# A change to a kernel

A Trainium2 kernel in Tile. Each change is traced through the code before it is run; then its result is given, and at the end why.

## The inputs

From the reference program:

~~~python
D_MODEL = 1024
BATCH = 1
SEQ = 2048
DEPTH = 1
DEC_BATCH = 1
DEC_SEQ = 2048
PAST_LEN = 128
HEAD_DIM = 64
A_HEADS = 8
A_KV_HEADS = 2
A_GROUP = A_HEADS // A_KV_HEADS
B_HEADS = 8
A_WIDTH = A_HEADS * HEAD_DIM
A_KV_WIDTH = A_KV_HEADS * HEAD_DIM
B_WIDTH = B_HEADS * HEAD_DIM
MIX_WIDTH = A_WIDTH + B_WIDTH
WINDOW = 128
A_BLOCK = 128
ROT_DIM = HEAD_DIM // 4
ROPE_THETA = 500000.0
GRID_W = 64
NA_ROWS_MAX = 8
NA_COLS = 16
NA_COL_BLOCK = 16
NA_KEY_COLS = 32
NA_N_COL_BLOCKS = GRID_W // NA_COL_BLOCK
PLE_DIM = 256
EPS = 1e-6
IN_WIDTHS = (A_WIDTH, A_KV_WIDTH, A_KV_WIDTH, A_WIDTH, B_WIDTH, B_WIDTH, B_WIDTH, B_WIDTH)
IN_WIDTH = sum(IN_WIDTHS)
IN_SPLITS = [int(v) for v in np.cumsum(IN_WIDTHS)[:-1]]
kernel_name = 'hymba_style_window_gqa_neighbourhood_encoder'
_drawn_inputs = setup_inputs
def setup_inputs(seed: int = 0) -> dict:
    key = jax.random.key(seed)
    ks = jax.random.split(key, 16)
    f32 = jnp.float32
    nrm = jax.random.normal
    return {
        'x_prompt': nrm(ks[0], (BATCH, SEQ, D_MODEL), f32),
        'x_sample': nrm(ks[1], (DEC_BATCH, DEC_SEQ, D_MODEL), f32),
        'p_prompt': nrm(ks[2], (DEPTH, BATCH, SEQ, PLE_DIM), f32),
        'p_sample': nrm(ks[3], (DEPTH, DEC_BATCH, DEC_SEQ, PLE_DIM), f32),
        'norm_w': 1.0 + 0.02 * nrm(ks[4], (DEPTH, D_MODEL), f32),
        'w_in': nrm(ks[5], (DEPTH, D_MODEL, IN_WIDTH), f32) * D_MODEL ** -0.5,
        'q_norm_a': 1.0 + 0.02 * nrm(ks[6], (DEPTH, HEAD_DIM), f32),
        'k_norm_a': 1.0 + 0.02 * nrm(ks[7], (DEPTH, HEAD_DIM), f32),
        'sink_a': 0.5 * nrm(ks[8], (DEPTH, A_HEADS), f32),
        'q_norm_b': 1.0 + 0.02 * nrm(ks[9], (DEPTH, HEAD_DIM), f32),
        'k_norm_b': 1.0 + 0.02 * nrm(ks[10], (DEPTH, HEAD_DIM), f32),
        'rpb_b': 0.1 * nrm(ks[11], (DEPTH, B_HEADS, 2 * NA_ROWS_MAX - 1, 2 * NA_COLS - 1), f32),
        'w_out': nrm(ks[12], (DEPTH, MIX_WIDTH, D_MODEL), f32) * MIX_WIDTH ** -0.5,
        'w_ple': nrm(ks[13], (DEPTH, PLE_DIM, D_MODEL), f32) * PLE_DIM ** -0.5,
        'w_ple_gate': nrm(ks[14], (DEPTH, D_MODEL, D_MODEL), f32) * D_MODEL ** -0.5,
    }
def setup_inputs(seed=0):
    import zlib
    import numpy as np
    out = dict(_drawn_inputs(seed))
    spreads = {}
    factors = {'norm_w': 8.0,
     'q_norm_a': 8.0,
     'k_norm_a': 8.0,
     'sink_a': 8.0,
     'q_norm_b': 8.0,
     'k_norm_b': 8.0,
     'rpb_b': 8.0,
     'p_prompt': 3.543,
     'p_sample': 3.551,
     'w_ple': 3.537,
     'w_ple_gate': 5.069}
    for name, (base, spread) in spreads.items():
        noise = np.random.default_rng([zlib.crc32(name.encode()), seed]).standard_normal(out[name].shape)
        drawn = base * np.exp(spread * noise) if base else spread * noise
        out[name] = jnp.asarray(drawn.astype(out[name].dtype))
    for name, factor in factors.items():
        out[name] = (out[name] * factor).astype(out[name].dtype)
    return out
~~~

## The kernel

This version passes the check below. Parts that the changes do not touch are left out, as marked.

~~~python
import heapq
from bisect import insort
from contextlib import ExitStack
from functools import partial
import numpy as np
import concourse.bass as bass
import concourse.tile as tile
from concourse import mybir
from concourse.masks import make_identity
F32 = mybir.dt.float32
F32R = mybir.dt.float32r
I32 = mybir.dt.int32
# ... lines 13 to 17 left out
NT = SEQ // 128
KT = DM // 128
HD = 64
NEG = -1.0e30
EPS = 1e-6
# ... lines 23 to 45 left out
PSB = {"pj": 3, "sc": 3, "ms": 2}
SB = 8
NU = 8
class Op:
    __slots__ = ("eng", "dur", "fn", "prio", "take", "wait", "ready", "end", "next", "free", "seq", "both", "late")
# ... lines 51 to 66 left out
class Flow:
    TAIL = {"NOP": 0, "PE": 200, "DVE": 112, "ACT": 127, "POOL": 60, "SP": 0}
# ... lines 69 to 76 left out
    def op(self, eng, dur, fn, deps=(), prio=0.0, take=(), free=(), tail=None, both=None, late=0.0):
        o = Op()
        o.late = late
        o.both = eng == "POOL" if both is None else both
        o.eng, o.dur, o.fn, o.prio = eng, dur, fn, prio
        o.take, o.free = take, free
        o.end, o.ready, o.wait, o.next = None, 0.0, 0, []
        o.seq = self.n
        self.n += 1
        for s in free:
            s.left += 1
        o.wait = 1
        for d in deps:
            if d is None:
                continue
            if d.end is None:
                o.wait += 1
                d.next.append(o)
            else:
                o.ready = max(o.ready, self.seen(d, o))
        self.drop(o)
        if tail is not None:
            o.dur = (dur, tail)
        return o
# ... lines 101 to 108 left out
    def emit(self, o, t):
# ... lines 110 to 114 left out
        else:
            o.end = (t + dur, t + dur + tail)
            self.clock[o.eng] = t + dur
            if o.both:
# ... lines 119 to 139 left out
    def run(self, stop=lambda: False):
        t = self.t
        while not stop():
            again, nxt = False, float("inf")
            for e in self.clock:
# ... lines 145 to 154 left out
                for x, (_, _, o) in enumerate(ripe):
                    at = max((s.when() for s in o.take), default=0.0)
                    at = max([at] + [v for s in o.free for k, v in s.readers.items() if k != e])
                    if o.both:
# ... lines 159 to 170 left out
                    return
                t = self.t = nxt
class Ordered:
    def __init__(self, tc, eng):
        self.tc, self.eng = tc, eng
    def __getattr__(self, name):
        f = getattr(self.eng, name)
        return lambda *a, **k: self.tc.keep_in_program_order(f(*a, **k))
MARGIN = {"NOP": 0, "PE": 300, "DVE": 60, "ACT": 60, "POOL": 60, "SP": 60}
AHEAD = 4000
LATE = 2000.0
CH = 1
KEEP = {"proj": 3, "prep": 2, "sc": 2}
def emit(ctx, tc, io):
    nc = tc.nc
    dram = ctx.enter_context(tc.tile_pool(name="dram", bufs=1, space=bass.MemoryType.DRAM))
    cp = ctx.enter_context(tc.tile_pool(name="const", bufs=1))
    ident = cp.tile([128, 128], F32, tag="ident", name="ident")
    make_identity(nc, ident)
    V, A, G, D = (Ordered(tc, e) for e in (nc.vector, nc.scalar, nc.gpsimd, nc.sync))
    nw = cp.tile([128, KT], F32, tag="nw", name="nw")
    D.dma_start(nw, io["norm_w"])
    mh_a = cp.tile([128, 2, 2, NT], F32, tag="mh_a", name="mh_a")
    ms_a = lambda f: mh_a[:, f // NT, 0, f % NT:f % NT + 1]
    hr_a = lambda f: mh_a[:, f // NT, 1, f % NT:f % NT + 1]
    rs_b = cp.tile([128, 2 * NT], F32, tag="rs_b", name="rs_b")
    ep_b = cp.tile([128, 2 * NT], F32, tag="ep_b", name="ep_b")
    ms_b = cp.tile([128, 2 * NT], F32, tag="ms_b", name="ms_b")
    mt = cp.tile([128, 128], F32, tag="mt", name="mt")
    half_neg = cp.tile([128, NT], F32, tag="half_neg", name="half_neg")
    G.memset(half_neg, -0.5)
    wk = cp.tile([128, 2], F32, tag="wk", name="wk")
    wkt = cp.tile([128, 4], F32, tag="wkt", name="wkt")
# ... lines 204 to 212 stand in the diff
    ms_d = dram.tile([2 * SEQ], F32, tag="ms_d", name="ms_d")
    hr_d = dram.tile([2 * SEQ], F32, tag="hr_d", name="hr_d")
    ple_d = [dram.tile([128, KT, 512], F32, tag=f"ple_d{b}", name=f"ple_d{b}") for b in range(NU)]
    x1_d = [dram.tile([128, KT, 512], F32, tag=f"x1_d{n}", name=f"x1_d{n}") for n in range(NU)]
    og_d = [dram.tile([128, KT, 512], F32, tag=f"og_d{n}", name=f"og_d{n}") for n in range(NU)]
    sums = [dram.tile([4, 128, 4, 512], F32, tag=f"sums{i}", name=f"sums{i}") for i in range(3)]
    w_g_c = dram.tile([4, 128, 2, 1024], F32, tag="w_g_c", name="w_g_c")
    v_d = {(half, s): dram.tile([32, 64, 4, 2, HD], F32, tag=f"v_d{half}{s}", name=f"v_d{half}{s}") for half in range(2) for s in range(2)}
    last_pe = []
    def pinned(ins):
        if last_pe:
            tc.add_manual_dep(ins.ins, last_pe.pop().name,
                              mybir.DependencyInfo(mybir.DependencyClass.NoSync, mybir.DependencyReason.DATA),
                              reason="tensor engine order")
        last_pe.append(ins.ins)
    def mm(out, lhsT, rhs, start, stop):
        pinned(nc.tensor.matmul(out, lhsT, rhs, start=start, stop=stop))
    def tr(out, in_):
        pinned(nc.tensor.transpose(out, in_, ident[:in_.shape[0], :in_.shape[0]]))
    F = Flow()
    op = F.op
    def dma(out, src, kb, deps=(), prio=0.0, take=(), free=()):
        return op("SP", 360, lambda: D.dma_start(out() if callable(out) else out, src() if callable(src) else src),
                  deps, prio, take, free, tail=2.8 * kb)
    copied_ops = []
    def copied(src, rows, width, prio, deps):
        n = src.shape[1]
        d = dram.tile([rows, n], F32, tag=src.tensor.name + "_c", name=src.tensor.name + "_c")
        copied_ops.append([dma(d[128 * j:128 * j + 128, c:c + width], src[128 * j:128 * j + 128, c:c + width],
                               width / 2, deps(), prio) for c in range(0, n, width) for j in range(rows // 128)])
        return d
    wa = [main.tile([128, 2, 512], F32R, tag=f"wa{j}", name=f"wa{j}", bufs=1) for j in range(KT)]
    wb = []
    def split_w(w, c, sc, load, prio):
        n = c.stop - c.start
        raw, hi, lo = lambda: w()[:, 1, c].bitcast(F32), lambda: w()[:, 0, c], lambda: w()[:, 1, c]
        if sc is None:
            a = op("ACT", 530 * n / 512, lambda: A.copy(hi(), raw()), [load], prio)
            return op("DVE", 605 * n / 512, lambda: V.tensor_tensor(out=lo(), in0=raw(), in1=hi().bitcast(F32), op=ALU.subtract),
                      [a], prio, both=True)
        a = op("ACT", 90 + 1.05 * n, lambda: A.activation(hi(), raw(), AF.Copy, scale=sc), [load], prio)
        return op("DVE", 110 + 1.09 * n, lambda: V.scalar_tensor_tensor(out=lo(), in0=raw(), scalar=sc, in1=hi().bitcast(F32),
                                                                        op0=ALU.mult, op1=ALU.subtract), [a], prio, both=True)
    def load_wide(tiles, n, src, scaled, prio, deps=()):
        done = []
        for j in range(n):
            w = lambda j=j: tiles[j]
            ld = dma(lambda w=w: w()[:, 1].bitcast(F32), src(j), 256, deps, prio)
# ... lines 261 to 275 left out
    st_pool = pool(2, [128, 512], F32, "st", True)
    sq_pool = pool(2, [128, 512], F32, "sq")
    pair = new([128, 2, 4096], F32R, "pair")
# ... lines 279 to 281 left out
    vv = big[2].rearrange("p (t h a d) -> p t h a d", t=NT, h=2, a=2)
# ... lines 283 to 302 left out
    kt_pool = Pool([misc[:, i].rearrange("p (h d) -> p h d", d=HD) for i in range(2)])
    ot_pool = Pool([misc[:, 2 + 2 * i:4 + 2 * i].rearrange("p i (a q) -> p i a q", a=2) for i in range(2)])
    of_pool = Pool([misc[:, 6 + i].rearrange("p (i q) -> p i q", i=2) for i in range(2)])
    qb_all = new([128, 8, 4, HD], F32, "qb")
# ... lines 307 to 318 left out
    def small(n, tag):
        if tag not in rings:
            rings[tag] = [new([128, 8, n], F32, tag), 0]
        r = rings[tag]
        r[1] += 1
        return r[0][:, r[1] % 8]
# ... lines 325 to 328 left out
    def set_up():
# ... lines 330 to 333 left out
        n1 = op("DVE", 90, lambda: V.tensor_scalar_mul(snk[:, 1, :], snk[:, 0, :], -1.0), l1, 2)
        l2 = dma(csv, io["rope"], 256, prio=2, take=[cs])
        l3 = dma(rw, io["rope_w"].partition_broadcast(128), 32, prio=2)
        out = [op("DVE", 420, partial(lambda i: V.tensor_tensor(
            out=tab[i // 2][:, i % 2], in0=csv()[:, i % 2], in1=rw[:, i].unsqueeze(1).broadcast_to([128, NT, 16]), op=ALU.mult), i),
            [l2, l3], 2, free=[cs], both=True) for i in range(4)]
        out.append(dma(mask, io["band"], 144, prio=2))
        out.append(n1)
        for t in (*q2_pool.tiles, q2_x):
            for e in range(2):
                G.memset(t[64 - 64 * e:128 - 64 * e, e].bitcast(F32), 0.0)
        for b in range(4):
            for t in s_block[b].tiles:
                if b:
                    G.memset(t[:, :32 * b], 0.0)
                if b < 3:
                    G.memset(t[:, 32 * b + 288:384], 0.0)
        return out
    def load_x(f, i, prio, deps=()):
        slot = Slot(st_pool if f > 2 else first_pool)
        src = io["x_a"][f] if f < 2 * NT else io["x_b"][f % (2 * NT)]
        return slot, dma(lambda: slot.t, src[:, 512 * i:512 * i + 512], 256, deps, prio, take=[slot])
    def split_x(f, prio):
        xs, done = Slot(x_pool), []
        for i in range(2):
            slot, ld = load_x(f, i, prio - 1.5 if f > 1 else prio)
            def hi_lo(i=i, slot=slot):
                return (slot.t.rearrange("p (k t) -> p k t", k=4), xs.t[:, 0, 4 * i:4 * i + 4], xs.t[:, 1, 4 * i:4 * i + 4])
            def hi(v=hi_lo):
                r, h, _ = v()
                A.copy(h, r)
            def lo(v=hi_lo):
                r, h, l = v()
                G.tensor_tensor(out=l, in0=r, in1=h.bitcast(F32), op=ALU.subtract)
            a = op("ACT", 530, hi, [ld, *done[:1]], prio, take=[xs] if i == 0 else ())
            done.append(op("POOL", 1295, lo, [a], prio, free=[slot]))
        if f < 3:
            first_uses.extend(done)
        return xs, done
    def project(f, name, n, cost, xs, xdone, w, wdone, prio, prev=None, free=(), chunk=1):
        bank, ops = Slot(banks), []
        for k in range(KT):
            if k % chunk:
                continue
            last = k + chunk == KT
            def go(k=k):
                ps, xr = bank.t[:, :n], xs.t
                for kk in range(k, k + chunk):
                    for i, (a, b) in enumerate(((0, 0), (0, 1), (1, 0))):
                        mm(ps, xr[:, a, kk, :], w(kk, b), kk == 0 and i == 0, kk == KT - 1 and i == 2)
            ops.append(op("PE", 3 * cost * chunk, go, [xdone[k // 4], *wdone[k:k + chunk], ops[-1] if ops else prev], prio,
                          take=[bank] if k == 0 else (), free=free if last else ()))
        return bank, ops
    stats_ops, root_ops = {}, {}
    def squares(f, prio):
        ssq, ee = small(12, "ssq"), small(1, "ee")
        sq = []
        for i in range(2):
            slot = Slot(st_pool if f > 2 else first_pool)
            s, t = divmod(f, NT)
            ld = dma(lambda slot=slot: slot.t, io["x_n"][s][128 * t:128 * t + 128][:, 512 * i:512 * i + 512], 256, (), prio - 1.5,
                     take=[slot])
            sq.append(op("ACT", 720, lambda i=i, slot=slot: A.activation(slot.t, slot.t, AF.Square, accum_out=ssq[:, 10 + i:11 + i]),
                         [ld], prio, free=[slot]))
        if f < 3:
# ... lines 399 to 408 stand in the diff
            r, vv_ = slot.t, v()
            cb_ = tab[tb][:, 0, t, :].unsqueeze(1).broadcast_to([128, n, 16])
            sb_ = tab[tb][:, 1, t, :].unsqueeze(1).broadcast_to([128, n, 16])
            G.tensor_tensor(out=r[:, 0, :n], in0=vv_[:, :, 0:16], in1=cb_, op=ALU.mult)
            G.tensor_tensor(out=r[:, 1, :n, 0:8], in0=vv_[:, :, 8:16], in1=sb_[:, :, 0:8], op=ALU.mult)
            G.tensor_tensor(out=r[:, 1, :n, 8:16], in0=vv_[:, :, 0:8], in1=sb_[:, :, 8:16], op=ALU.mult)
            G.tensor_tensor(out=vv_[:, :, 0:16], in0=r[:, 0, :n], in1=r[:, 1, :n], op=ALU.add)
        return op("POOL", 1560 if n == 8 else 950, go, deps, prio, take=[slot], free=[slot])
    oa_ops, ob_ops, ple_ops = {}, {}, {}
    scores, values, keys_of, vals_of, q_of, q_slot = {}, {}, {}, {}, {}, {}
    filler_n = [0]
    def low(x):
        return 1000 + x
    def proj_a(f, w_k, wk_done, w_q, wq_done, ready):
        s, t = divmod(f, NT)
        pr = f - 1.6
        ssq, ee, st = squares(f, pr - 0.4 if f else 0.0)
        xs, xdone = split_x(f, pr - 0.5 if f > 1 else -5 + 1.5 * f)
# ... lines 427 to 442 stand in the diff
                                                   in1=y[:, 8:10].unsqueeze(2).broadcast_to([128, 2, HD]), op=ALU.mult),
# ... lines 444 to 450 stand in the diff
        vals_of[f] = [v1, v2]
        rp = rope(k3, 2, 1, t, [m, *ready], pr)
        kb = Slot(banks)
        kp = op("PE", 110, lambda: tr(kb.t[:, :128], k3().rearrange("p h d -> p (h d)")), [rp], pr, take=[kb], free=[kts])
        cc = slice(128 * t, 128 * t + 128)
        keys_of[f] = []
        oldk = [o for g in (t - 1, t, t + 1) for o in scores.get((s - 1, g), ())]
        for e in range(2):
            p, z = 64 * e, 64 - 64 * e
            k1 = op("ACT", 275, lambda p=p, e=e: A.activation(ks_a[p:p + 64, e, cc], kb.t[p:p + 64, :128], AF.Copy, scale=wk[p:p + 64, 0:1]),
                    [kp, *oldk], pr, free=[kb])
            k2 = op("DVE", 275, lambda p=p, z=z, e=e: V.scalar_tensor_tensor(
                out=ks_a[z:z + 64, e, cc], in0=kb.t[p:p + 64, :128], scalar=wk[p:p + 64, 0:1],
                in1=ks_a[p:p + 64, e, cc].bitcast(F32), op0=ALU.mult, op1=ALU.subtract), [k1], pr, free=[kb])
            keys_of[f] += [k1, k2]
        qb, qops = project(f, "pq", 512, 231, xs, xdone, w_q, wq_done, low(2 * f + 1 if f else 2.5), free=[xs], chunk=CH if f > 1 else 1)
        after_pe[f] = qops[-1]
        sq3 = Slot(sq_pool)
# ... lines 469 to 477 stand in the diff
                                                   in1=y[:, 0:8].unsqueeze(2).broadcast_to([128, 8, HD]), op=ALU.mult),
               [r], pr, take=[qs_], free=[qb])
        q_of[f] = rope(q3, 8, 0, t, [m, *ready], pr)
    def prep_q(f):
        n, in_a = (4, True) if f < 2 * NT else (2, False)
        w = 128 * n
        pr = f - 0.9
        src, bank = q_slot[f], Slot(banks)
        def go():
            q = src.t.rearrange("p (h d) -> p h d", d=HD) if in_a else src.t
            for i in range(n):
                tr(bank.t[:, 128 * i:128 * i + 128], q[:, 2 * i:2 * i + 2, :].rearrange("p h d -> p (h d)"))
        t = op("PE", 110 * n, go, [q_of[f]], pr, take=[bank], free=[src])
        q2 = Slot(q2_pool if in_a else q2b_pool)
        if in_a:
            q1 = [Slot(q1_pool), Slot(q1_pool)]
            hi = [lambda i=i: q1[i].t for i in range(2)]
        else:
            one = Slot(q1_pool)
            q1 = [one, one]
            hi = [lambda i=i: one.t[:, 256 * i:256 * i + 256] for i in range(2)]
        out, first_hi = [], None
        if in_a:
            src_of = lambda a: bank.t[a:a + 64].rearrange("p (i b q) -> p i b q", b=4, q=32)
            dst_of = lambda x: x.rearrange("p (b i q) -> p i b q", b=4, q=32)
        else:
            src_of = lambda a: bank.t[a:a + 64, :w]
            dst_of = lambda x: x
        for e in range(2):
            a, z = 64 * e, 64 - 64 * e
            def high(e=e, a=a):
                if in_a:
                    A.copy(dst_of(hi[e]()[a:a + 64]), src_of(a))
                else:
                    A.activation(hi[e]()[a:a + 64], src_of(a), AF.Copy, scale=wk[a:a + 64, 1:2])
            def rest(e=e, a=a):
# ... lines 514 to 516 left out
                else:
                    V.scalar_tensor_tensor(out=out, in0=src_of(a), scalar=wk[a:a + 64, 1:2], in1=high, op0=ALU.mult, op1=ALU.subtract)
            o1 = op("ACT", 92 + 0.78 * w, high, [t, first_hi], pr,
                    take=[q1[e]] if in_a else [q1[0]] if e == 0 else (), free=[bank])
            o2 = op("DVE", 85 + 1.04 * w, rest, [o1, *out[:1]], pr, take=[q2] if e == 0 else (), free=[bank])
            if in_a:
                o3 = dma(lambda e=e, z=z: hi[e]()[z:z + 64].bitcast(F32), lambda e=e, a=a: hi[e]()[a:a + 64].bitcast(F32), w / 4, [o1], pr)
            else:
                o3 = op("POOL", 480, lambda e=e, a=a, z=z: G.tensor_copy(out=hi[e]()[z:z + 64], in_=hi[e]()[a:a + 64].bitcast(F32)), [o1], pr)
# ... lines 526 to 530 left out
    def softmax(parts, deps, sink, pr, lat, held):
        nm, rd = small(4, "nm"), small(4, "rd")
        den = small(8, "den").rearrange("p (i a) -> p i a", a=2)
        ss, tt, used, at = [], [], [], []
        for i, (n, go, bias, slot, c0) in enumerate(parts):
            bank, right = Slot(banks), Slot(sc_right)
            o = op("PE", 2 * (14 + n / 2.4), partial(go, bank), [*deps, *sc_line[-1:]], pr + 0.02 * i, take=[bank, right], free=held)
# ... lines 538 to 541 left out
            tt.append(op("DVE", 75 + 1.04 * n, lambda i=i, bank=bank, bias=bias, n=n: V.tensor_tensor_reduce(
                out=at[i](), in0=bank.t[:, :n], in1=bias(), scale=-1.0, scalar=3.0e38 if sink is None else sink[1],
                op0=ALU.add, op1=ALU.min, accum_out=nm[:, i:i + 1]), [o, *lat, *tt_line[-1:]], pr, take=[slot], free=[bank, right]))
            tt_line.append(tt[-1])
        ex = [op("ACT", 300 + 0.79 * n, lambda i=i: A.activation(at[i](), at[i](), AF.Exp, bias=nm[:, i:i + 1], scale=-1.0,
                                                               accum_out=den[:, i, 0:1]), [tt[i]], pr + 0.01 * i)
              for i, (n, *_) in enumerate(parts)]
        if sink is not None:
            ex.append(op("ACT", 110, lambda: A.activation(den[:, :, 1], nm, AF.Exp, bias=sink[0]), tt, pr))
        def inverse():
            if sink is not None:
                V.tensor_reduce(out=rd, in_=den, op=ALU.add, axis=AX.X)
            V.reciprocal(out=rd, in_=den[:, :, 0] if sink is None else rd)
        r = op("DVE", 100 if sink is None else 220, inverse, ex, pr)
        dv = [op("POOL", 265 + 0.85 * n, lambda i=i: G.tensor_scalar(
            out=at[i](), in0=at[i](), scalar1=rd[:, i:i + 1], scalar2=1.0, op0=ALU.mult, op1=ALU.mult),
# ... lines 558 to 560 left out
    def unit_a(f, kv, q):
# ... lines 562 to 564 left out
        pr = f + 0.5 * kv
# ... lines 566 to 578 left out
        for j in range(nk):
# ... lines 580 to 586 left out
            h = op("ACT", 493, lambda bank=bank, pr_=pr_: A.copy(pr_.t[:, 0], bank.t), [o], pr + 0.2, free=[bank])
            l = op("DVE", 612, lambda bank=bank, pr_=pr_: V.tensor_tensor(out=pr_.t[:, 1], in0=bank.t, in1=pr_.t[:, 0].bitcast(F32),
                                                                          op=ALU.subtract), [h], pr + 0.2, free=[bank])
            pd.append((pr_, h, l))
            pt_ops.append(o)
        bank, po = Slot(banks), []
        for j in range(nk):
            def go(j=j):
                v = vv[:, k0 + j, kv].rearrange("p a d -> p (a d)")
                for i in range(2):
                    mm(bank.t, v, pd[j][0].t[:, i], j == 0 and i == 0, j == nk - 1 and i == 1)
            po.append(op("PE", 462, go, [*vals_of[s * NT + k0 + j], pd[j][1], pd[j][2], po[-1] if po else None], pr + 0.25 + 0.01 * j,
                         take=[bank] if j == 0 else (), free=[pd[j][0]]))
        values.setdefault((s, t), []).extend(po)
        ot = Slot(ot_pool)
        o2 = lambda: ot.t[:, :, 0, :]
        o4 = lambda: ot.t[:, :, 0, :].rearrange("p i (b q) -> p i b q", q=32)
        ph2 = lambda: bank.t.rearrange("p (b i e q) -> p e i b q", b=4, e=2, q=32)
        done = []
        for e in range(2):
            a, z = 64 * e, 64 - 64 * e
            c = op("ACT", 272, lambda e=e, a=a, z=z: A.copy(o4()[a:a + 64], ph2()[z:z + 64, e]), [po[-1], *done[:1]], pr + 0.3,
                   take=[ot] if e == 0 else (), free=[bank])
            done.append(op("DVE", 345, lambda e=e, a=a: V.tensor_tensor(out=o4()[a:a + 64], in0=ph2()[a:a + 64, e], in1=o4()[a:a + 64], op=ALU.add),
                           [c], pr + 0.3, free=[bank]))
        oa_ops.setdefault(4 * s + t // 4, []).append(
            dma(oa_d[s].rearrange("(i p) q -> p i q", p=128)[:, 2 * kv:2 * kv + 2, 128 * t:128 * t + 128], o2, 128, done, pr + 0.3, free=[ot]))
        ends.setdefault(f, []).extend([*used, *tt, *po, *done, *pt_ops])
    def proj_b(f, w_qk, qk_done, w_v, v_done, prios, gate):
        half, st = divmod(f - 2 * NT, 2 * NT)
        s, j = divmod(st, NT)
        b, cb = divmod(j, 4)
        pr = f - 5.8
        xs, xdone = split_x(f, pr - 1.0)
# ... lines 621 to 633 stand in the diff
            V.tensor_tensor(out=dst.t, in0=bank.t[:, 64 * c0:64 * c0 + 256].rearrange("p (h d) -> p h d", d=HD),
                            in1=y[:, c0:c0 + 4].unsqueeze(2).broadcast_to([128, 4, HD]), op=ALU.mult)
        mk = op("DVE", 345, lambda: norm(kts, 4), [r], pr, take=[kts], free=[bank])
        q_of[f] = op("DVE", 345, lambda: norm(qs_, 0), [r], pr + 0.2, take=[qs_], free=[bank])
        kb = Slot(banks)
        def go():
            for i in range(2):
                tr(kb.t[:, 128 * i:128 * i + 128], kts.t[:, 2 * i:2 * i + 2, :].rearrange("p h d -> p (h d)"))
        users = [o for g in users_of(b, cb) for o in scores.get((half, s - 1, g) if s else (half - 1, 1, g), ())]
        kp = op("PE", 220, go, [mk, gate, *users], pr, take=[kb], free=[kts])
        keys_of[f] = []
        for e in range(2):
            a, z = 64 * e, 64 - 64 * e
            def hl(e=e, a=a, z=z):
                src = kb.t[a:a + 64, :256].rearrange("p (i c r) -> p i c r", i=2, r=8)
                return (src, *(ks_b[p:p + 64, :, e, 8 * b:8 * b + 8, 16 * cb:16 * cb + 16].rearrange("p i r c -> p i c r") for p in (a, z)))
            def k1(v=hl):
                src, hi, _ = v()
                A.copy(hi, src)
            def k2(v=hl):
                src, hi, lo = v()
                V.tensor_tensor(out=lo, in0=src, in1=hi.bitcast(F32), op=ALU.subtract)
            o1 = op("ACT", 560, k1, [kp], pr, free=[kb])
            o2 = op("DVE", 540, k2, [o1], pr, free=[kb])
            keys_of[f] += [o1, o2]
        after_pe[f] = (ops[-1], ops[-1])
        if half:
            return
        vb, vops = project(f, "pv", 512, 231, xs, xdone, w_v, v_done, low(prios[1]), free=[xs], chunk=CH)
        after_pe[f] = (ops[-1], vops[-1])
        for hf in range(2):
            sv = Slot(sq_pool)
            v4 = lambda sv=sv: sv.t.bitcast(F32R).rearrange("p (h a d) -> p h a d", a=2, d=HD)
            vp = lambda hf=hf: vb.t[:, 256 * hf:256 * hf + 256].rearrange("p (h d) -> p h d", d=HD)
            vpr = pr + 0.1 + 0.2 * hf
            o1 = op("ACT", 381, lambda v4=v4, vp=vp: A.activation(v4()[:, :, 0, :], vp(), AF.Copy, scale=rs_b[:, st:st + 1]),
                    [vops[-1], stats_ops[s][1]], vpr, take=[sv], free=[vb])
            o2 = op("DVE", 405, lambda v4=v4, vp=vp: V.scalar_tensor_tensor(
                out=v4()[:, :, 1, :], in0=vp(), scalar=rs_b[:, st:st + 1], in1=v4()[:, :, 0, :].bitcast(F32),
                op0=ALU.mult, op1=ALU.subtract), [o1], vpr, free=[vb])
            vals_of[hf, st] = dma(v_d[hf, s][8 * b:8 * b + 8, 16 * cb:16 * cb + 16].rearrange("r c h a d -> c r (h a d)"),
# ... lines 675 to 682 left out
    def unit_b(f, q):
        half, st = divmod(f - 2 * NT, 2 * NT)
        s, j = divmod(st, NT)
# ... lines 686 to 690 left out
        pr = float(f)
        base = f - st % NT
# ... lines 693 to 718 left out
        for x, h in enumerate((0, 2, 1, 3)):
# ... lines 720 to 727 left out
            pv = lambda p_t=p_t: p_t.t.rearrange("p a b -> p (a b)").rearrange("p (j a q) -> p j a q", a=2, q=128)
            a = op("ACT", 92 + 100 * nch, lambda pf=pf, pv=pv: A.copy(pv()[:kc, :nch, 0], pf()), [o], pr + 0.3, free=[pb])
            l = op("DVE", 80 + 133 * nch, lambda pf=pf, pv=pv: V.tensor_tensor(out=pv()[:kc, :nch, 1], in0=pf(),
                                                                               in1=pv()[:kc, :nch, 0].bitcast(F32), op=ALU.subtract),
# ... lines 732 to 734 left out
            def po(h=h, i2=i2, pv=pv, bank=bank):
                for j in range(nch):
                    mm(bank.t[:, 256 * i2:256 * i2 + 256], vws[j].t[:kc, 128 * h:128 * h + 128],
                       pv()[:kc, j].rearrange("p a q -> p (a q)"), j == 0, j == nch - 1)
            prev = op("PE", 120 * nch, po, [a, l, prev, *vl], pr + 0.4 + 0.05 * x, take=[bank] if i2 == 0 else (), free=[p_t, *vws])
            mul_ops.setdefault(f, []).append(prev)
            if i2 == 1:
                z, y = 64 * e, 64 - 64 * e
                pq = lambda bank=bank: bank.t.rearrange("p (i a q) -> p i a q", i=2, a=2)
                c = op("ACT", 493, lambda z=z, y=y, pq=pq: A.copy(ot.t[z:z + 64], pq()[y:y + 64]), [prev, *done[:1]], pr + 0.45,
                       take=[ot] if e == 0 else (), free=[bank])
                done.append(op("DVE", 612, lambda z=z, pq=pq: V.tensor_tensor(out=ot.t[z:z + 64], in0=pq()[z:z + 64], in1=ot.t[z:z + 64], op=ALU.add),
                               [c], pr + 0.45, free=[bank]))
        tail_ops[f] = [*used, *tt, *done]
        score_ops[f] = [*used, *tt]
        of = Slot(of_pool)
        g = op("POOL", 744, lambda: G.tensor_tensor(
            out=of.t.rearrange("p i (r c) -> p i c r", c=16), in0=ot.t[:, :, 0].rearrange("p i (c r) -> p i c r", r=8),
            in1=ot.t[:, :, 1].rearrange("p i (c r) -> p i c r", r=8), op=ALU.add), done, pr + 0.5, take=[of], free=[ot])
        tail_ops[f].append(g)
        ob_ops.setdefault(4 * s + b, [])
        tail_ops[f].append(dma(ob_d[s][b, :, 2 * half:2 * half + 2, cb, :], lambda: of.t, 128, [g], pr + 0.5, free=[of]))
        ob_ops[4 * s + b].append(tail_ops[f][-1])
    regrouped = []
    def regroup(s):
        c = slice(NT * s, NT * s + NT)
        pr = NT * s + NT
        bank, back = Slot(banks), Slot(banks)
        own = [root_ops[f] for f in range(NT * s, NT * s + NT)]
        t1 = op("PE", 110, lambda: tr(bank.t[:32, :128], mh_a[:, s].rearrange("p a t -> p (a t)")), own, pr, take=[bank])
        c1 = op("DVE", 150, lambda: V.tensor_copy(out=mt[:32], in_=bank.t[:32, :128]), [t1, *(regrouped[-1:])], pr, free=[bank])
        l0 = dma(ms_d[s * SEQ:(s + 1) * SEQ].rearrange("(t p) -> t p", p=128), mt[:NT], 8, [c1], pr)
        l1 = dma(hr_d[s * SEQ:(s + 1) * SEQ].rearrange("(t p) -> t p", p=128), mt[NT:2 * NT], 8, [c1], pr)
        rows = ms_d[s * SEQ:(s + 1) * SEQ].rearrange("(b r k c) -> b k r c", r=8, k=4, c=16)
        ls = [dma(mt[4 * b:4 * b + 4].rearrange("k (r c) -> k r c", c=16), rows[b], 8, [l0, l1], pr) for b in range(4)]
        c2 = op("DVE", 150, lambda: V.tensor_copy(out=mt[32:32 + NT].rearrange("p (c r) -> p c r", r=8),
# ... lines 771 to 777 stand in the diff
        stats_ops[s] = (v, rsqrt(ms_b[:, c], rs_b[:, c], NT, [v], pr + 1))
    sum_ops = {}
    def combine(gate, prio):
        prev = gate
        for i in range(3):
            for j in range(4):
                w = (io["w_in"][:, 2304:3328], io["w_out"], io["w_gate"])[i]
                r = raw
                ld = [dma(r[:, h], w[512 * h + 128 * j:512 * h + 128 * j + 128], 512, prev, (prio if i < 2 or j < 3 else 80)) for h in range(2)]
                if i == 0:
                    ld = [op("POOL", 1600, lambda h=h, j=j: G.tensor_scalar(out=r[:, h], in0=r[:, h], scalar1=nw[:, 4 * h + j:4 * h + j + 1],
                                                                         scalar2=1.0, op0=ALU.mult, op1=ALU.mult), [ld[h]], prio) for h in range(2)]
                    ld = [dma(w_g_c[j].rearrange("p h c -> p (h c)"), r.rearrange("p h c -> p (h c)"), 1024, ld, (prio if i < 2 or j < 3 else 80))]
                    sum_ops.setdefault("g", []).extend(ld)
                a11, a21, a12, a22 = r[:, 0, :512], r[:, 0, 512:], r[:, 1, :512], r[:, 1, 512:]
                for out, x, y, o in ((a22, a21, a22, ALU.add), (a21, a11, a21, ALU.subtract),
                                     (a11, a22, a11, ALU.subtract), (a12, a12, a11, ALU.subtract)):
                    ld = [op("POOL", 1295, lambda out=out, x=x, y=y, o=o: G.tensor_tensor(out=out, in0=x, in1=y, op=o), ld, prio)]
                prev = [dma(sums[i][j].rearrange("p q c -> p (q c)"), r.rearrange("p h c -> p (h c)"), 1024, ld, (prio if i < 2 or j < 3 else 80))]
                sum_ops.setdefault(i, []).extend(prev)
    embed_ops = []
    def embed(b, w_p, p_done, prio, gate):
        s, u = divmod(b, 4)
        xs, done = Slot(x_pool), []
        hl = lambda: xs.t.rearrange("p a k t -> p (a k t)").rearrange("p (a k t) -> p a k t", a=2, k=2)
        for k in range(2):
            slot = Slot(st_pool)
            ld = dma(lambda slot=slot: slot.t, io["p_t"][s][128 * k:128 * k + 128, 512 * u:512 * u + 512], 256, (), prio - 2.2, take=[slot])
            a = op("ACT", 530, lambda k=k, slot=slot: A.copy(hl()[:, 0, k], slot.t), [ld, *done[:1]], prio - 1.5, take=[xs] if k == 0 else ())
            done.append(op("POOL", 1295, lambda k=k, slot=slot: G.tensor_tensor(out=hl()[:, 1, k], in0=slot.t, in1=hl()[:, 0, k].bitcast(F32),
                                                                           op=ALU.subtract), [a], prio - 1.5, free=[slot]))
        for m in range(KT):
            bank, ev, prev = Slot(banks), Slot(ev_pool), None
# ... lines 811 to 817 left out
            e = op("ACT", 500, lambda bank=bank, ev=ev: A.activation(ev.t, bank.t, AF.Copy, scale=0.5), [prev], prio, free=[bank])
            ple_ops.setdefault(b, []).append(dma(ple_d[b][:, m], lambda ev=ev: ev.t, 256, [e], prio, free=[ev]))
    def first_w(src, parts, prio):
# ... lines 821 to 823 left out
        for i, (w, sc) in enumerate(parts):
            c = 512 // n
            raw = lambda i=i: slot.t[:, c * i:c * i + c]
            a = op("ACT", 90 + 1.05 * c, lambda w=w, sc=sc, raw=raw: A.activation(w[:, 0], raw(), AF.Copy, scale=sc), [ld], prio)
            out.append(op("DVE", 110 + 1.09 * c, lambda w=w, sc=sc, raw=raw: V.scalar_tensor_tensor(
                out=w[:, 1], in0=raw(), scalar=sc, in1=w[:, 0].bitcast(F32), op0=ALU.mult, op1=ALU.subtract), [a], prio, free=[slot], both=True))
# ... lines 830 to 938 left out
    def load_q(i, name, prio, deps):
# ... lines 940 to 947 left out
        for j in range(4):
            part = lambda x, j=j: sets[name][j][:, x]
            ld = dma(lambda part=part: part(1).bitcast(F32), src(j), 256, [*deps, *own], prio)
            a = op("ACT", 530, lambda part=part: A.copy(part(0), part(1).bitcast(F32)), [ld], prio + 0.01)
            w_done[i, name].append(op("DVE", 605, lambda part=part: V.tensor_tensor(
                out=part(1), in0=part(1).bitcast(F32), in1=part(0).bitcast(F32), op=ALU.subtract), [a], prio + 0.01, both=True))
    load_q(0, "a11", PR - 13, [after_pe[f][1] for f in (2 * HB - 2, 2 * HB - 1)])
    for name, gate, pr in (("a12", emb_end, -3), ("s2", sc_end, -2), ("s1", sc_end, -1)):
# ... lines 956 to 966 left out
    def operand(m):
# ... lines 968 to 970 left out
        pr = T0 + m - 1.8
        (b11, r11), (b12, r12), (b21, r21), (b22, r22) = (quarters[n, h, t] for h in range(2) for t in range(2))
        def two(out, x, y, deps, o=ALU.subtract, take=(), free=()):
            d = op("DVE", 2205, lambda: V.tensor_tensor(out=out(), in0=x.t, in1=y(), op=o), deps, pr, take, free, both=True)
# ... lines 975 to 991 left out
        a = op("ACT", 1810, lambda: A.copy(hi.t, src.t), [last], pr, take=[hi], free=[src])
# ... lines 993 to 1000 left out
    def product(m):
# ... lines 1002 to 1009 left out
        for mp in range(4):
            if first:
                acc[key, mp] = [Slot(banks), None, None]
            st = acc[key, mp]
            def go(st=st, mp=mp):
                w, c = sets[name], 128 * mp
                o = [x.t.rearrange("p (k t) -> p k t", k=4) for x in (hi, lo)]
                for k in range(4):
                    for j, (x, y) in enumerate(((0, 0), (1, 0), (0, 1))):
                        pinned(nc.tensor.matmul(st[0].t, w[k][:, x, c:c + 128], o[y][:, k], start=first and k == 0 and j == 0,
                                                stop=k == 3 and j == 2, skip_group_check=True))
            st[1] = op("PE", 2770, go, [ha, la, *wd, st[1], st[2], *(mul_ops[PR - 1][:1] if m == 0 else ())], T0 + m + 0.1 * mp, take=[st[0]] if first else (),
                       free=[hi, lo] if mp == 3 else ())
            product_ops[m].append(st[1])
            q, last = {0: ((0, 0), 0), 1: ((0, 0), 1), 2: ((1, 0), 0), 3: ((1, 1), 0), 4: ((1, 1), 1), 5: ((1, 0), 1), 6: ((0, 1), 1)}[i]
            st[2] = result(n, m, q, mp, st[0], st[1], last, free=[st[0]])
    def result(n, m, q, mp, bank, pe, last, free):
# ... lines 1027 to 1030 left out
        pr = T0 + m + 0.5
# ... lines 1032 to 1037 left out
        if stage == 1 and (not last or single):
            ld = dma(lambda: rt.t, io["x_r"][u][:, mm_], 256, product_ops[m - 1][mp:mp + 1], pr - 2.5, take=[rt])
            r[1] = op("DVE", 612, lambda: V.tensor_tensor(out=rt.t, in0=bank.t, in1=rt.t, op=ALU.add), [pe, ld], pr, free=free)
        elif not last:
            r[1] = op("ACT", 493, lambda: A.copy(rt.t, bank.t), [pe], pr, take=[rt], free=free)
# ... lines 1043 to 1045 left out
        if not single:
            r[1] = read = op("DVE", 612, lambda: V.tensor_tensor(out=rt.t, in0=bank.t, in1=rt.t, op=ALU.add), [pe, r[1]], pr, free=free)
# ... lines 1048 to 1053 left out
        if stage == 0:
# ... lines 1055 to 1059 left out
            z = op("DVE", 612, lambda: V.tensor_tensor(out=rt.t, in0=src(), in1=rs.t, op=ALU.mult),
                   [pe, r[1], rl], pr, take=[rt] if single else (), free=[rs, *own], both=not single)
            y = op("ACT", 540, lambda: A.activation(rt.t, rt.t, AF.Silu), [z], pr)
            def gate():
# ... lines 1064 to 1067 left out
                G.tensor_tensor(out=v, in0=v, in1=w, op=ALU.mult)
            o = op("POOL", 1500 if h else 1290, gate, [y, ld], pr, free=[side])
# ... lines 1070 to 1072 left out
        a = op("ACT", 540, lambda: A.activation(rt.t, src(), AF.Tanh, scale=0.5), [pe, r[1]], pr, take=[rt] if single else (), free=own)
        y = op("DVE", 612, lambda: V.scalar_tensor_tensor(out=rt.t, in0=rt.t, scalar=1.0, in1=side.t, op0=ALU.add, op1=ALU.mult),
               [a, ld], pr, free=[side], both=True)
        x1 = quarters[n, h, t][0]
        o = op("POOL", 1300, lambda: G.tensor_tensor(out=rt.t, in0=rt.t, in1=x1.t[:, 512 * mp:512 * mp + 512], op=ALU.add),
# ... lines 1078 to 1126 left out
def kernel(x_prompt, x_sample, p_prompt, p_sample, norm_w, w_in, q_norm_a, k_norm_a, sink_a,
# ... lines 1128 to 1142 left out
    qa, ka, qb, kb = (f(a)[0] for a in (q_norm_a, k_norm_a, q_norm_b, k_norm_b))
    qk_norms = np.stack([np.concatenate([a, a]) for a in (qa, ka, qb, kb)], 1)
# ... lines 1145 to 1170 left out
~~~

## The check

Each version is built for the chip and then run in the instruction-level simulator with its race detector on. The run must end, and the outputs must be finite and agree with the reference within bounds. A version can fail by a data race, a semaphore race, a deadlock, NaN or inf, wrong values, a read of memory that it has not written, or a refusal by the build. The simulator fills memory that was never written with NaN and refuses most reads of bytes that still belong to an earlier tile. Tile gives a tile its slot at its first write; tiles of one tag take their slots in the order in which the code first writes them, while other ready work may be reordered; a deadlock over slots is found when the kernel is built.

## Change 1, to the kernel above

~~~diff
--- before.py
+++ after.py
@@ -204,9 +204,9 @@
     D.dma_start(wkt, io["qk_norms"])
     V.tensor_tensor(out=wk[:, 0:1], in0=wkt[:, 0:1], in1=wkt[:, 1:2], op=ALU.mult)
     V.tensor_tensor(out=wk[:, 1:2], in0=wkt[:, 2:3], in1=wkt[:, 3:4], op=ALU.mult)
-    V.tensor_scalar_mul(wk, wk, 0.125)
-    V.memset(wk[0:16, 0:1], 0.125)
-    V.memset(wk[64:80, 0:1], 0.125)
+    V.tensor_scalar_mul(wk, wk, 0.125 * HD)
+    V.memset(wk[0:16, 0:1], 0.125 * HD)
+    V.memset(wk[64:80, 0:1], 0.125 * HD)
     main = ctx.enter_context(tc.tile_pool(name="main", bufs=1))
     oa_d = [dram.tile([512, SEQ], F32, tag=f"oa_d{s}", name=f"oa_d{s}") for s in range(2)]
     ob_d = [dram.tile([4, 128, 4, 4, 128], F32, tag=f"ob_d{s}", name=f"ob_d{s}") for s in range(2)]
@@ -399,10 +399,13 @@
             first_uses.extend(sq)
         def ms():
             V.tensor_scalar(out=ms_a(f), in0=ssq[:, 10:11], scalar1=ssq[:, 11:12], scalar2=1.0 / DM, op0=ALU.add, op1=ALU.mult)
-            V.tensor_scalar(out=ee, in0=ms_a(f), scalar1=EPS, scalar2=EPS * EPS, op0=ALU.mult, op1=ALU.add)
+            V.tensor_scalar(out=ee, in0=ms_a(f), scalar1=HD * EPS, scalar2=HD * EPS * EPS, op0=ALU.mult, op1=ALU.add)
         return ssq, ee, op("DVE", 200, ms, sq, prio)
     def rsqrt(v, y, n, deps, prio):
-        return op("POOL", 250 + 175 * n, lambda: G.tensor_tensor(out=y, in0=v, in1=half_neg[:, :n], op=ALU.pow), deps, prio, both=False)
+        return op("POOL", 393 + 153 * n, lambda: G.tensor_tensor(out=y, in0=v, in1=half_neg[:, :n], op=ALU.pow), deps, prio, both=False)
+    def norms(ssq, eps, y, n, deps, prio):
+        return op("POOL", 393 + 153 * n, lambda: G.tensor_scalar(out=y, in0=ssq, scalar1=eps, scalar2=-0.5, op0=ALU.add, op1=ALU.pow),
+                  deps, prio, both=False)
     def rope(v, n, tb, t, deps, prio):
         slot = Slot(r_pool)
         def go():
@@ -427,16 +430,14 @@
         bank, ops = project(f, "pk", 256, 120, xs, xdone, w_k, wk_done, low(2 * f), chunk=CH if f > 1 else 1)
         first_pe[f] = ops[0]
         sq = Slot(sq_pool)
-        vr, y = small(11, "vr"), small(12, "y")
+        y = small(12, "y")
         a = op("ACT", 190, lambda: A.activation(sq.t[:, :128], bank.t[:, 0:128], AF.Square), [ops[-1]], pr, take=[sq], free=[bank])
         b = op("DVE", 210, lambda: V.tensor_reduce(out=ssq[:, 8:10], in_=sq.t[:, :128].rearrange("p (h d) -> p h d", d=HD),
                                                    op=ALU.add, axis=AX.X), [a], pr, free=[sq])
-        def var_k():
-            G.tensor_scalar(out=vr[:, 8:10], in0=ssq[:, 8:10], scalar1=1.0 / HD, scalar2=ee, op0=ALU.mult, op1=ALU.add)
-            G.tensor_scalar(out=vr[:, 10:11], in0=ms_a(f), scalar1=EPS, scalar2=1.0, op0=ALU.add, op1=ALU.mult)
-        c = op("POOL", 200, var_k, [b, st], pr)
-        r = rsqrt(vr[:, 8:11], y[:, 8:11], 3, [c], pr)
-        root_ops[f] = op("DVE", 80, lambda: V.tensor_scalar_mul(hr_a(f), y[:, 10:11], 1.0), [r], pr + 1)
+        rx = op("POOL", 546, lambda: G.tensor_scalar(out=y[:, 10:11], in0=ms_a(f), scalar1=EPS, scalar2=-0.5, op0=ALU.add, op1=ALU.pow),
+                [st], pr, both=False)
+        r = norms(ssq[:, 8:10], ee, y[:, 8:10], 2, [b, st], pr)
+        root_ops[f] = op("DVE", 80, lambda: V.tensor_scalar_mul(hr_a(f), y[:, 10:11], 1.0), [rx], pr + 1)
         kts = Slot(kt_pool)
         k3 = lambda: kts.t[:, 0:2, :]
         m = op("DVE", 210, lambda: V.tensor_tensor(out=k3(), in0=bank.t[:, 0:128].rearrange("p (h d) -> p h d", d=HD),
@@ -444,7 +445,7 @@
                [r], pr, take=[kts], free=[bank])
         old = [o for g in (t - 1, t, t + 1) for o in values.get((s - 1, g), ())]
         pv = lambda: bank.t[:, 128:256].rearrange("p (h d) -> p h d", d=HD)
-        v1 = op("ACT", 275, lambda: A.activation(vv[:, t, :, 0, :], pv(), AF.Copy, scale=y[:, 10:11]), [r, *old], pr + 0.3, free=[bank])
+        v1 = op("ACT", 275, lambda: A.activation(vv[:, t, :, 0, :], pv(), AF.Copy, scale=y[:, 10:11]), [ops[-1], rx, *old], pr + 0.3, free=[bank])
         v2 = op("DVE", 275, lambda: V.scalar_tensor_tensor(out=vv[:, t, :, 1, :], in0=pv(), scalar=y[:, 10:11],
                                                            in1=vv[:, t, :, 0, :].bitcast(F32), op0=ALU.mult, op1=ALU.subtract),
                 [v1], pr + 0.3, free=[bank])
@@ -469,9 +470,7 @@
         a = op("ACT", 508, lambda: A.activation(sq3.t, qb.t, AF.Square), [qops[-1]], pr, take=[sq3], free=[qb])
         b = op("DVE", 600, lambda: V.tensor_reduce(out=ssq[:, 0:8], in_=sq3.t.rearrange("p (h d) -> p h d", d=HD), op=ALU.add, axis=AX.X),
                [a], pr, free=[sq3])
-        c = op("POOL", 110, lambda: G.tensor_scalar(out=vr[:, 0:8], in0=ssq[:, 0:8], scalar1=1.0 / HD, scalar2=ee,
-                                                    op0=ALU.mult, op1=ALU.add), [b, st], pr)
-        r = rsqrt(vr[:, 0:8], y[:, 0:8], 8, [c], pr)
+        r = norms(ssq[:, 0:8], ee, y[:, 0:8], 8, [b, st], pr)
         qs_ = q_slot[f] = Slot(qa_pool)
         q3 = lambda: qs_.t.rearrange("p (h d) -> p h d", d=HD)
         m = op("DVE", 615, lambda: V.tensor_tensor(out=q3(), in0=qb.t.rearrange("p (h d) -> p h d", d=HD),
@@ -621,13 +620,11 @@
         bank, ops = project(f, "pqk", 512, 231, xs, xdone, w_qk, qk_done, low(prios[0]), free=[xs], chunk=CH)
         first_pe[f] = ops[0]
         sq = Slot(sq_pool)
-        ssq, vr, y = small(12, "ssq")[:, :8], small(11, "vr")[:, :8], small(12, "y")[:, :8]
+        ssq, y = small(12, "ssq")[:, :8], small(12, "y")[:, :8]
         a = op("ACT", 508, lambda: A.activation(sq.t, bank.t, AF.Square), [ops[-1]], pr, take=[sq], free=[bank])
         c = op("DVE", 600, lambda: V.tensor_reduce(out=ssq, in_=sq.t.rearrange("p (h d) -> p h d", d=HD), op=ALU.add, axis=AX.X),
                [a], pr, free=[sq])
-        c = op("POOL", 110, lambda: G.tensor_scalar(out=vr, in0=ssq, scalar1=1.0 / HD, scalar2=ep_b[:, st:st + 1], op0=ALU.mult, op1=ALU.add),
-               [c, stats_ops[s][0]], pr)
-        r = rsqrt(vr, y, 8, [c], pr)
+        r = norms(ssq, ep_b[:, st:st + 1], y, 8, [c, stats_ops[s][0]], pr)
         kts, qs_ = Slot(kt_pool), Slot(qb_pool)
         q_slot[f] = qs_
         def norm(dst, c0):
@@ -771,7 +768,7 @@
                                                   in_=mt[:NT].rearrange("p (r c) -> p c r", c=16)), ls, pr)
         t2 = op("PE", 110, lambda: pinned(nc.tensor.transpose(back.t[:, :NT], mt[32:32 + NT], ident[32:32 + NT, 32:32 + NT])), [c2], pr, take=[back])
         def var():
-            V.tensor_scalar(out=ep_b[:, c], in0=back.t[:, :NT], scalar1=EPS, scalar2=EPS * EPS, op0=ALU.mult, op1=ALU.add)
+            V.tensor_scalar(out=ep_b[:, c], in0=back.t[:, :NT], scalar1=HD * EPS, scalar2=HD * EPS * EPS, op0=ALU.mult, op1=ALU.add)
             V.tensor_scalar(out=ms_b[:, c], in0=back.t[:, :NT], scalar1=EPS, scalar2=None, op0=ALU.add)
         v = op("DVE", 300, var, [t2], pr + 1, free=[back])
         regrouped.append(v)
~~~

### Trace

1. Hunks in order.
   - `wk`: both columns of the [128,2] tile are scaled by `0.125 * HD` instead of 0.125; rows 0:16 and 64:80 of column 0 are set to the same value.
   - `squares`: `ee` gains a factor HD. `rsqrt` has a new modelled duration. The new helper `norms` is one Pool `tensor_scalar` with add, then pow.
   - `proj_a`, key part: ring `vr` and op `var_k` go; `rx` writes `y[:, 10:11]`, `norms` writes `y[:, 8:10]`, and `root_ops` waits on `rx`.
   - `v1`: deps become `[ops[-1], rx, *old]`.
   - `proj_a`, query part: one `norms` writes `y[:, 0:8]`.
   - `proj_b`: `vr` goes; `norms` uses `ep_b[:, st:st+1]`.
   - `regroup`: `ep_b` gains a factor HD; `ms_b` is unchanged.

2. Key and query roots. Before: `ssq * (1.0 / HD) + ee`, then power -0.5, with `ee = EPS*ms + EPS*EPS`. After: `(ssq + HD*EPS*ms + HD*EPS*EPS) ** -0.5`, which is `(HD * (ssq/HD + ee_old)) ** -0.5`. With HD = 64 the new root is the old one divided by 8. The epsilon term carries its factor in both `squares` and `var`, so families A and B agree on this.

3. Does the scale return exactly once per score? In A, q carries 1/8 and k carries 1/8, so the product is short by 64. Keys are then scaled by `wk[p:p + 64, 0:1]` in both `k1` and `k2`, and `wk` is now 64 times larger. The A query path in `prep_q` uses `A.copy`, with no `wk`. The net is 64/64 = 1.
   In B, keys go through plain `A.copy` and subtract, while the query takes `scale=wk[a:a + 64, 1:2]` in `high` and again in the printed branch of `rest`. The net is again 1. The high and low parts use the same factor, so the low part remains the residue of the high part.

4. Are some rows of A missed? The rotary rows 0:16 and 64:80 are overwritten after `V.tensor_scalar_mul(wk, wk, 0.125 * HD)`, and both memsets write `0.125 * HD` = 8. Row 10 gets 8, row 40 gets qa*ka*8, and row 70 gets 8. Each is 64 times its former value. `rope` is linear in its input, so a 1/8 passing through `tab` stays 1/8. The sink and the additive bias therefore meet scores of the old size.

5. Do any other readers expect the old `y`? Column 10 is not a head norm. `rx` computes `(ms + EPS) ** -0.5`, the same value that `var_k` and `rsqrt` gave. `v1` and `v2` scale values by it, and `hr_a` copies it. No factor of 8 enters there. `ms_b` and `rs_b` keep their formula and still call `rsqrt`, with `half_neg[:, :n]` for n = NT = 16, which the full memset covers. B's values use `rs_b`, so they keep their scale.

6. Operands of the new instruction. `G.tensor_scalar` takes `scalar1=eps`, a [128,1] fp32 SBUF pointer, and `scalar2=-0.5`, an immediate. The old Pool code mixed the two kinds in the other position (`scalar1=1.0 / HD, scalar2=ee`), while softmax has a pointer first and an immediate second. All operands are SBUF: `ssq`, `ee`, `ep_b`, `ms_a` and `y`, so the Trainium skill's ban on GpSimd touching PSUM is not met. Pool already runs `ALU.pow` in `tensor_tensor`; the form with a scalar exponent is new. The Trainium skill does not say whether Pool's `tensor_scalar` takes pow, so a residual risk stays open. Bases are a sum of squares plus a positive term, so a negative base is impossible.

7. Dependencies of `v1`. It reads `bank.t[:, 128:256]` and `y[:, 10:11]`. Formerly both were covered through `r`, which waited on `c`, `b`, `a` and `ops[-1]`. `rx` waits only on `st`, so the bank would be unguarded without an added edge; the added `ops[-1]` names the last matmul op of the key bank. `v2` follows `v1`. The write to `vv[:, t]` still waits on `old`. `m` keeps `[r]`, and `r` waits on `b`, which follows `ops[-1]`. The bank's free list is still `a`, `m`, `v1`, `v2`.

8. `y` is a ring of 8 with no `Slot`: `r[0][:, r[1] % 8]`. Could `rx` of tile f+8 overwrite `y[:, 10:11]` of tile f before `v1`, `v2` or `root_ops[f]` read it? `rx` now comes right after `st`, which is before the projection.
   - First trips: f = 0 to 7 use distinct slots, so there is no earlier reader.
   - f = 8 shares its slot with f = 0. `squares(8)` has priority 8 - 1.6 - 0.4 = 6.0 and its loads 4.5. `root_ops[0]` has -0.6 and `v1` of f = 0 has -1.3.
   - f = 31 shares with f = 23. `squares` is at 29.0, `root_ops[23]` at 22.4, `v1` at 21.7.
   Priority alone is no dependency. `squares(f)` takes `st_pool`, the same two-buffer pool through which `split_x` feeds `x_pool`, but the grant rule is left out. The same depth already guarded `ssq[:, 10:12]` and `ee`: `squares(8)` overwrites the slot of tile 0 when it runs, and tile 0's query norm reads `ee` after its query projection. That projection (`low(2 * f + 1 if f else 2.5)`) is ranked after the key projection feeding `v1`. An overrun reaching `v1` would thus normally have reached `ee` sooner. This makes it improbable, though the printed lines do not close it by an edge.

9. Ring alignment: `ssq` advances once per `squares` and once per `proj_b`, and so does `y`. Removing `vr` shifts neither, since `small` counts per tag. In B, `y` is written after its own projection, as before.

10. Lifetimes of `ssq` and `ee`. Their last reader was the short `c`; now it is `norms`, one step later in content but the same position in the chain, with deps `[b, st]`. `ep_b` is read after `stats_ops[s][0]`, the op `v` that writes it.

11. `regroup` transposes `mh_a[:, s]`, both halves. `own` lists `root_ops`, which write `hr_a`; each follows `rx`, which follows `st`, the writer of `ms_a`. All 32 columns are written before the transpose. Every name is still defined: `vr` has no printed use left, and `rx` and `norms` precede their uses. The lambda of `rx` captures `y` and `f`, which are not rebound in `proj_a`; `r` is rebound but captured by no lambda.

12. Semaphores come from Tile out of the accesses. `rx` and both `norms` write disjoint columns of `y` on one engine, each on its own partitions. The Trainium skill's warning about Q7 cores reading partitions written by another core does not apply to such per-partition work. No new slot, bank or tag is taken, and space only shrinks.

13. Weighing. The algebra closes in A, in B and in the value path. The riskiest new access is the early write of `y[:, 10:11]` by `rx` together with the earlier `v1`; the bank side closes with `[ops[-1], rx, *old]`, and the ring side rests on the depth that `ee` already relied on. The remaining doubts are pow in Pool's `tensor_scalar` and an unseen ring overrun, in that order. The forecast is a pass.

Verdict before the run: it passes the check (chance of passing: 86 in 100).

### Result

The version was refused by the build.

~~~text
AssertionError: tensor_scalar on nc.gpsimd: op0=add and op1=pow must each be one of bypass, add, subtract, mult, max, min, is_equal, is_gt, is_ge, is_le, is_lt, the Pool engine's TENSOR_SCALAR op set (neuron-cc: NCC_IXCG966 "Instruction engine check failed (Pool)"; a bit-vector op pair is a Vector-engine-only form there, NCC_IBIR766). not_equal and the bit-vector ops run on nc.vector.tensor_scalar; divide, pow, mod and abs_max on neither engine's tensor_scalar
  line 164, in run: self.emit(o, t)
  line 127, in emit: o.fn()
  line 437, in <lambda>: rx = op("POOL", 546, lambda: G.tensor_scalar(out=y[:, 10:11], in0=ms_a(f), scalar1=EPS, scalar2=-0.5, op0=ALU.add, op1=ALU.pow),
  line 178, in <lambda>: return lambda *a, **k: self.tc.keep_in_program_order(f(*a, **k))
~~~

## Trying a fix

Step 6 left this doubt open. The build refuses `op0=add` with `op1=pow` at `rx`, and `norms` carries the same pair. Both need a legal add and multiplication by 1.0, then `tensor_tensor` pow with `half_neg`, as in `rsqrt`. The HD folding and the early `rx` stay.

~~~diff
--- before.py
+++ after.py
@@ -405,6 +405,8 @@
         return op("POOL", 393 + 153 * n, lambda: G.tensor_tensor(out=y, in0=v, in1=half_neg[:, :n], op=ALU.pow), deps, prio, both=False)
     def norms(ssq, eps, y, n, deps, prio):
-        return op("POOL", 393 + 153 * n, lambda: G.tensor_scalar(out=y, in0=ssq, scalar1=eps, scalar2=-0.5, op0=ALU.add, op1=ALU.pow),
-                  deps, prio, both=False)
+        def go():
+            G.tensor_scalar(out=y, in0=ssq, scalar1=eps, scalar2=1.0, op0=ALU.add, op1=ALU.mult)
+            G.tensor_tensor(out=y, in0=y, in1=half_neg[:, :n], op=ALU.pow)
+        return op("POOL", 503 + 153 * n, go, deps, prio, both=False)
     def rope(v, n, tb, t, deps, prio):
         slot = Slot(r_pool)
@@ -435,6 +437,5 @@
         b = op("DVE", 210, lambda: V.tensor_reduce(out=ssq[:, 8:10], in_=sq.t[:, :128].rearrange("p (h d) -> p h d", d=HD),
                                                    op=ALU.add, axis=AX.X), [a], pr, free=[sq])
-        rx = op("POOL", 546, lambda: G.tensor_scalar(out=y[:, 10:11], in0=ms_a(f), scalar1=EPS, scalar2=-0.5, op0=ALU.add, op1=ALU.pow),
-                [st], pr, both=False)
+        rx = norms(ms_a(f), EPS, y[:, 10:11], 1, [st], pr)
         r = norms(ssq[:, 8:10], ee, y[:, 8:10], 2, [b, st], pr)
         root_ops[f] = op("DVE", 80, lambda: V.tensor_scalar_mul(hr_a(f), y[:, 10:11], 1.0), [rx], pr + 1)
~~~

Every changed Pool `tensor_scalar` now pairs add with mult, both in the message's list, and pow runs only in the `tensor_tensor` form that `rsqrt` already used. The intermediate sits in the same columns of `y`, so no tile or space is added, and `half_neg` has 16 columns against at most 8 used. The ring reuse of `y` by the early `rx` remains the main risk, with the shifted schedule behind it; both look small. Chance of passing: 89 in 100.

The patched version passed the check.

The pass confirms the cure: both illegal pairs are gone, while the HD folding, the removal of `vr` and the early `rx` remain; nothing was run on a chip. It gives up the single-instruction root. Two wordings need correction: multiplication by 1.0 is one choice, since `bypass` is also in the list, and "at most 8 used" holds for the `norms` calls only, as `rsqrt(ms_b[:, c], rs_b[:, c], NT, ...)` uses 16.

## Why change 1 failed

The rule comes from the message: each instruction has its own op set, and power is outside that of `tensor_scalar` on the Pool and the Vector engine alike. Before the change, `rsqrt` kept these lines legal, because it raised to the power with `tensor_tensor` and the exponent tile `half_neg`, after a separate instruction had added the epsilon.

On a chip. The build refuses this version, so no program exists and nothing reaches a chip.

The trace in hindsight. Step 6 reached the right instruction and went wrong in how it was weighed. It noted that "the form with a scalar exponent is new" and left a residual risk; step 13 then forecast a pass. What it leaned on, `tensor_tensor` with pow, is a different instruction, with its own op set.

The printed code gave a hint. The passing kernel keeps a whole tile of -0.5, `half_neg`, and spends a separate `tensor_scalar` before each root. Every printed Pool `tensor_scalar` there uses only mult and add, even padding with `scalar2=1.0` and mult.

Step 8's doubt, the early write of `y[:, 10:11]`, still applies to the patched version, where `rx` waits only on `st`. The scheduler lines that would decide it are left out, so the pass shows only that the emitted order gave no failure in this run. The scale algebra of steps 2 to 5 holds on recount, and the patched version keeps it.

To carry over. When a change gives an instruction an ALU op that it did not carry before, check each of its ops against the set of that instruction on that engine; a legal `pow` in `tensor_tensor` says nothing about `pow` in `tensor_scalar`.
